# A change to a kernel

A Trainium2 kernel in raw Bass. Each change is traced through the code before it is run; then its result is given, and at the end why.

## The inputs

From the reference program:

~~~python
D_MODEL = 2048
BATCH = 1
SEQ = 512
DEPTH = 1
CHUNK = 64
N_MEM = 256
EPS = 1e-6
DSA_HEADS = 8
DSA_HEAD_DIM = 128
DSA_LATENT = 256
IDX_HEADS = 8
IDX_DIM = 64
TOPK_MAX = 256
Q_BLOCK = 128
ML_HEADS = 4
ML_QK_DIM = 128
ML_V_DIM = 256
CONV_W = 4
D_MIX = DSA_HEADS * DSA_HEAD_DIM + ML_HEADS * ML_V_DIM
IN_SIZES = (
    DSA_HEADS * DSA_HEAD_DIM,
    DSA_LATENT,
    IDX_HEADS * IDX_DIM,
    IDX_DIM,
    IDX_HEADS,
    ML_HEADS * ML_QK_DIM,
    ML_HEADS * ML_QK_DIM,
    ML_HEADS * ML_V_DIM,
    ML_HEADS,
    ML_HEADS,
    ML_HEADS * ML_V_DIM,
)
D_IN = sum(IN_SIZES)
X_HEADS = 4
X_HEAD_DIM = D_MODEL // X_HEADS
N_GROUPS = 4
EXP_PER_GROUP = 8
N_EXPERTS = N_GROUPS * EXP_PER_GROUP
TOPK_IN_GROUP = 2
D_EXPERT = 512
MOE_BLOCK = 128
kernel_name = "hybrid_dsa_mlstm_hiermoe_layer"
~~~

The reference program's inputs, by name, type and shape:

~~~text
x: float32 [1, 512, 2048]
mem: float32 [1, 256, 2048]
norm_mix_g: float32 [1, 2048]
w_in: float32 [1, 2048, 4944]
kv_norm_g: float32 [1, 256]
k_idx_norm_g: float32 [1, 64]
w_uk: float32 [1, 256, 8, 128]
w_uv: float32 [1, 256, 8, 128]
conv_w: float32 [1, 4, 1024]
conv_b: float32 [1, 1024]
gate_b: float32 [1, 8]
ml_norm_g: float32 [1, 1024]
w_out: float32 [1, 2048, 2048]
norm_x_g: float32 [1, 2048]
mem_norm_g: float32 [1, 2048]
w_cq: float32 [1, 2048, 2048]
w_ckv: float32 [1, 2048, 4096]
w_co: float32 [1, 2048, 2048]
norm_ffn_g: float32 [1, 2048]
w_group: float32 [1, 2048, 4]
b_group: float32 [1, 4]
w_router: float32 [1, 2048, 32]
b_router: float32 [1, 32]
w_gate: float32 [1, 32, 2048, 512]
w_up: float32 [1, 32, 2048, 512]
w_down: float32 [1, 32, 512, 2048]
final_norm_g: float32 [2048]
~~~

## The kernel

This version passes the check below. Parts that the changes do not touch are left out, as marked.

~~~python
from contextlib import ExitStack
import numpy as np
import concourse.bass as bass
from concourse import mybir
F32 = mybir.dt.float32
F32R = mybir.dt.float32r
I32 = mybir.dt.int32
U32 = mybir.dt.uint32
ALU = mybir.AluOpType
ACT = mybir.ActivationFunctionType
AX = mybir.AxisListType
P = 128
EPS = 1e-6
T, D = 512, 2048
TT = T // P
KT = D // P
# ... lines 17 to 27 left out
NE = G * EG
F = 512
FT = F // P
BLOCK = 64
MAX_MORE = (2 * T - 1) // BLOCK
# ... lines 33 to 40 left out
def layer(nc, x, mem, norm_mix_g, w_in, kv_norm_g, k_idx_norm_g, w_uk, w_uv, conv_w, conv_b, gate_b,
          ml_norm_g, w_out, norm_x_g, mem_norm_g, w_cq, w_ckv, w_co, norm_ffn_g, w_group, b_group,
          w_router, b_router, w_gate, w_up, w_down, final_norm_g, out):
    with ExitStack() as ctx:
        def at(name, shape, off_kb, dt=F32):
            return nc.alloc_sbuf_tensor_at(name, shape, dt, offset=BASE + int(off_kb * KB))
        def sem(name):
            return ctx.enter_context(nc.semaphore(name))
# ... lines 49 to 51 left out
        act_hi = at("act_hi", [P, KT, T], 32, F32R)
        act_lo = at("act_lo", [P, KT, T], 64, F32R)
# ... lines 54 to 86 left out
        x_q = at("x_q", [P, KT, T], 96)
        mem_in = at("mem_in", [P, MT, D], 64)
        mem_hi = at("mem_hi", [P, KT, N_MEM], 32, F32R)
        mem_lo = at("mem_lo", [P, KT, N_MEM], 48, F32R)
        mem_gain = at("mem_gain", [P, D], 174)
        mem_xs = [at(f"mem_xs{r}", [P, D], 182 + 8 * r) for r in range(2)]
        mem_junk = at("mem_junk", [P, D], 80)
        x_k = at("x_k", [P, KT, N_MEM], 168)
# ... lines 95 to 107 stand in the diff
        fin_gain = at("fin_gain", [P, D], 174)
        y_back = at("y_back", [P, 2, D], 96)
        xs_f = at("xs_f", [P, D], 128)
        fin_o = [at(f"fin_o{r}", [P, D], 112 + 8 * r) for r in range(2)]
# ... lines 112 to 118 left out
        ident = small("ident", [P, P])
# ... lines 120 to 136 left out
        psd = [ctx.enter_context(nc.psum_tensor(f"psd{m}", [P, 512], F32)) for m in range(4)]
        psx = [ctx.enter_context(nc.psum_tensor(f"psx{m}", [P, 512], F32)) for m in range(4)]
        low[0] = 198.0
        before = small("before", [P, P])
        ones_sq = small("ones_sq", [P, P])
        slot_none = small("slot_none", [2 * NB, BLOCK // 2 * 4], I32)
        slot_new = small("slot_new", [P, TT, 2, 4], I32)
        slots = small("slots", [BLOCK, NB, 4], I32)
        take_idx = small("take_idx", [BLOCK, 4], I32)
        put_idx = small("put_idx", [BLOCK, 4], I32)
# ... lines 147 to 152 left out
        more_i = small("more_i", [1, MAX_MORE + 1], I32)
# ... lines 154 to 196 left out
        slot_rows = nc.dram_tensor("slot_rows", (NB * BLOCK, 4), I32, kind="Internal").ap()
# ... lines 198 to 214 left out
        consts = sem("consts")
# ... lines 216 to 236 left out
            sem(s) for s in ("xl_done", "xl_max", "x_exp", "x_prob", "xt_done", "xt_out", "xo_done",
                             "xo_hi", "xo_lo"))
        r_land, r_done, r_chose, r_neg, r_exp, r_rank, r_row, none_land, slot_store, slot_land = (
# ... lines 240 to 250 stand in the diff
        h_store = [sem(f"h_store{r}") for r in range(2)]
        f_store = [sem(f"f_store{r}") for r in range(2)]
        fg_land = sem("fg_land")
        SEGS = [("misc", 1, MISC), ("head_t", 5, 512), ("head_n", 4, 512), ("out", 4, 512),
# ... lines 255 to 265 left out
        SEG_SRC = {
# ... lines 267 to 276 left out
        def wait_alone(eng, sem_, value, base_sem, base_value):
            if not isinstance(value, int):
                eng.compute_val(value)
            eng.wait_ge(base_sem, base_value)
            eng.wait_ge(sem_, value)
        @block.sync
        def _(sp):
            def piece(name, i, j, wait=True):
                src, c0 = SEG_SRC[name]
# ... lines 286 to 289 left out
                cols = slice(col, col + w) if isinstance(col, int) else bass.ds(col, w)
                sp.dma_start(w_raw[j % 4][:, :, 0:w], src[:, 2 * j:2 * j + 2, cols]).then_inc(w_land[j % 4], 16)
# ... lines 292 to 345 left out
            sp.dma_start(r_bias[:, G:G + NE], b_router[0:1, :].to_broadcast([P, NE])).then_inc(r_land, 16)
            sp.wait_ge(route_consts, 1)
            sp.dma_start(slot_rows.rearrange("(p n) c -> p (n c)", p=2 * NB), slot_none[:, :]).then_inc(none_land, 16)
# ... lines 349 to 387 stand in the diff
                if t >= 1:
                    sp.wait_ge(f_add, 2 * t)
                sp.dma_start(y_back[:, :, :], y_rows.rearrange("(k t p) d -> t p k d", k=2, p=P)[t]).then_inc(back_land, 16)
# ... lines 391 to 396 left out
        def _(pool):
            pool.memset(ident[:, :], 0.0).then_inc(pool_own, 1)
            pool.memset(ones_col[:, :], 1.0).then_inc(consts, 1)
            pool.wait_ge(pool_own, 1)
            pool.affine_select(out=ident[:, :], in_=ident[:, :], compare_op=ALU.not_equal, fill=1.0, base=0,
                               pattern=[[-1, P]], channel_multiplier=1).then_inc(consts, 1)
# ... lines 403 to 420 left out
            pool.iota(iota_m[:, :], [[BLOCK, 8]], base=BLOCK, channel_multiplier=0,
# ... lines 422 to 433 left out
            pool.memset(xg[:, :], 0.0).then_inc(xg_zero, 1)
            pool.wait_ge(none_land, 16)
            pool.wait_ge(r_row, 1)
            for t in range(TT):
                for k in range(2):
                    pool.indirect_dma_start(
                        out=slot_rows[:, :], out_offset=bass.IndirectOffsetOnAxis(ap=row_i[:, t, k:k + 1], axis=0),
                        in_=slot_new[:, t, k, :], in_offset=None,
                        bounds_check=NB * BLOCK - 1, oob_is_err=False).then_inc(slot_store, 16)
# ... lines 443 to 445 left out
            col = lambda b: bass.ds(b, 1) if not isinstance(b, int) else slice(b, b + 1)
            def take(b):
                if not (isinstance(b, int) and b == 0):
                    pool.wait_ge(xg_turned, b)
                pool.tensor_copy(take_idx[:, :], slots[:, col(b), :].rearrange("s b c -> s (b c)")).then_inc(take_copied, 1)
                wait_alone(pool, take_copied, b + 1, slot_land, 16)
                pool.indirect_dma_start(
                    out=xg[:, :], out_offset=None, in_=h_rows[:, :],
                    in_offset=bass.IndirectOffsetOnAxis(ap=take_idx[:, 0:1], axis=0),
                    bounds_check=T - 1, oob_is_err=False).then_inc(xg_land, 16)
            def put(b):
                if not (isinstance(b, int) and b == 0):
                    wait_alone(pool, y_store, b * 16, slot_land, 16)
                pool.tensor_copy(put_idx[:, :], slots[:, col(b), :].rearrange("s b c -> s (b c)")).then_inc(put_copied, 1)
                pool.wait_ge(put_copied, b + 1)
                wait_alone(pool, y_out_a, b * 2 + 2, slot_land, 16)
                pool.wait_ge(y_out_d, b * 2 + 2)
                pool.indirect_dma_start(
                    out=y_rows[:, :], out_offset=bass.IndirectOffsetOnAxis(ap=put_idx[:, 1:2], axis=0),
                    in_=y_sb[:, :], in_offset=None,
                    bounds_check=2 * T - 1, oob_is_err=False).then_inc(y_store, 16)
            pool.wait_ge(xg_zero, 1)
# ... lines 468 to 475 left out
            n_more = pool.value_load(more_i[0:1, MAX_MORE:MAX_MORE + 1], min_val=0, max_val=MAX_MORE)
# ... lines 477 to 480 left out
            pool.wait_ge(y_store, n_more * 16 + 16 * NE)
            pool.sem_inc(experts_done, 1)
        @block.tensor
        def _(pe):
            def dense(name, mode, n_tok=512):
                base, n, w = first[name], SEG_N[name], SEG_W[name]
                hi, lo = (mem_hi, mem_lo) if name in ("k", "v") else (act_hi, act_lo)
                def one(i):
                    b = base + i
                    for j in range(8):
                        pe.wait_ge(lo_done, b * 8 + (j + 1))
                        for m in range(4):
                            for kk in range(2):
                                kt = 2 * j + kk
                                if kt == 0 and not (isinstance(b, int) and b == 0):
                                    pe.wait_ge(bank_free[m], b)
                                wh, wl = w_hi[j % 2][:, kk, :], w_lo[j % 2][:, kk, :]
                                if mode == "features":
                                    o = psd[m][:, 0:n_tok]
                                    c = slice(P * m, P * m + P)
                                    pairs = [(wh[:, c], hi[:, kt, 0:n_tok]), (wh[:, c], lo[:, kt, 0:n_tok]),
                                             (wl[:, c], hi[:, kt, 0:n_tok])]
                                elif mode == "tokens":
                                    o = psd[m][:, 0:w]
                                    c = slice(P * m, P * m + P)
                                    pairs = [(hi[:, kt, c], wh[:, 0:w]), (hi[:, kt, c], wl[:, 0:w]),
                                             (lo[:, kt, c], wh[:, 0:w])]
                                else:
                                    o = psd[m][:, 0:256]
                                    c = slice(P * (m // 2), P * (m // 2) + P)
                                    v = slice(256 * (m % 2), 256 * (m % 2) + 256)
                                    pairs = [(hi[:, kt, c], wh[:, v]), (hi[:, kt, c], wl[:, v]),
                                             (lo[:, kt, c], wh[:, v])]
                                for q, (a, c) in enumerate(pairs):
                                    ins = pe.matmul(o, a, c, start=(kt == 0 and q == 0), stop=(kt == KT - 1 and q == 2))
                                if kt == KT - 1:
# ... lines 517 to 535 left out
            pe.wait_ge(consts, 2)
# ... lines 537 to 575 left out
            for i in range(TT):
# ... lines 577 to 605 left out
                for h in range(DSA_H):
# ... lines 607 to 609 left out
                    if h % 4 == 3:
# ... lines 611 to 615 left out
                        for c in range(CT):
                            for k in range(i + 1):
                                ins = pe.matmul(psd[c][:, :], c_kv[:, k, P * c:P * c + P],
# ... lines 619 to 627 left out
                for g in range(2):
                    for h in range(4):
                        for c in range(CT):
                            hh = 4 * g + h
                            ins = pe.matmul(psd[2 + g][:, P * h:P * h + P], w_uv_s[:, c, DSA_D * hh:DSA_D * hh + DSA_D],
# ... lines 633 to 636 left out
            for g in range(2):
                for t in range(TT):
                    ins = pe.transpose(psx[g][0:ML_H, P * t:P * t + P],
                                       misc[:, t, MISC - 8 + 4 * g:MISC - 4 + 4 * g], ident[:, :])
                ins.then_inc(g_turned, 1)
            nr = (CONV + 1) * 8
            pe.transpose(psx[3][:, 0:nr], conv_rows[:, :], ident[0:nr, 0:nr]).then_inc(c_turned, 1)
            pe.wait_ge(g_sumd, 1)
            pe.wait_ge(g_em, 1)
            for t in range(TT):
                pe.transpose(psx[2][:, 4 * t:4 * t + 4], rows[4][:, P * t:P * t + P], ident[0:ML_H, 0:ML_H])
                ins = pe.transpose(psx[2][:, 16 + 4 * t:20 + 4 * t], rows[6][:, P * t:P * t + P], ident[0:ML_H, 0:ML_H])
# ... lines 649 to 652 left out
            for h in range(ML_H):
# ... lines 654 to 669 left out
                for i in range(TT):
                    o = psd[i // 2][:, 256 * (i % 2):256 * (i % 2) + 256]
# ... lines 672 to 674 left out
                    for j in range(i + 1):
                        ins = pe.matmul(psd[2 + h % 2][:, i:i + 1], p_ml[:, j, P * i:P * i + P], ones_col[:, :],
# ... lines 677 to 680 left out
            for f in range(8):
                if f >= 4:
                    pe.wait_ge(m_lo, f - 3)
                for t in range(TT):
                    ins = pe.transpose(psx[f % 4][:, P * t:P * t + P], hs[:, t, P * f:P * f + P], ident[:, :])
# ... lines 686 to 705 left out
            def x_turn(n):
# ... lines 707 to 709 left out
                for m in range(MT):
                    ins = pe.transpose(psx[2 + n % 2][:, P * m:P * m + P], xp[n % 2][:, P * m:P * m + P], ident[:, :])
                ins.then_inc(xt_done, 1)
            def x_values(h):
                pe.wait_ge(xt_out, TT * h + TT)
                for d in range(4):
                    if h:
                        pe.wait_ge(xo_lo, 4 * (h - 1) + d + 1)
                    for m in range(MT):
                        c = X_D * h + P * d
                        ins = pe.matmul(psd[d][:, :], x_v[:, m, c:c + P], xp_t[:, h % 2, m, :],
# ... lines 721 to 734 left out
            for t in range(TT):
                for kt in range(KT):
                    ins = pe.matmul(psx[t][:, 0:G + NE], h_t[:, kt, P * t:P * t + P], w_r[:, kt, :],
                                    start=(kt == 0), stop=(kt == KT - 1))
# ... lines 739 to 747 left out
            def turn_rows(b):
                wait_alone(pe, xg_land, b * 16 + 16, consts, 2)
                for k in range(KT):
# ... lines 751 to 777 stand in the diff
            turn_rows(1)
            down(0)
# ... lines 780 to 791 stand in the diff
            with pe.Fori(0, MAX_MORE) as b:
# ... lines 793 to 800 stand in the diff
            def split(name, i, j):
                b = first[name] + i
                w = SEG_W[name] if j < 8 else SEG_W[NEXT[name]] if SEG_N[name] == 1 or isinstance(i, int) else SEG_W[name]
# ... lines 804 to 808 left out
                act.activation(w_hi[j % 2][:, :, 0:w], w_raw[j % 4][:, :, 0:w], ACT.Copy).then_inc(hi_done, 1)
# ... lines 810 to 827 left out
            def norm(name, src, junk_, turned_out):
                n, base = NORM_N[name], NORM_AT[name]
                for t in range(n):
                    src_ready = src(t)
# ... lines 832 to 844 left out
            def turned_to(hi):
                def go(t, g):
                    act.activation(hi[:, 4 * g:4 * g + 4, P * t:P * t + P],
                                   psx[g][:, :].rearrange("p (k n) -> p k n", k=4), ACT.Copy).then_inc(n_hi, 1)
# ... lines 849 to 855 left out
            dense("misc", lambda i, m: act.activation(misc[:, m, :], psd[m][:, 0:MISC], ACT.Copy))
# ... lines 857 to 867 left out
            dense("head_t", lambda i, m: act.activation(proj_t[:, bass.ds(i * 4 + m, 1) if not isinstance(i, int) else
                                                               slice(4 * i + m, 4 * i + m + 1), :], psd[m][:, :], ACT.Copy))
            act.wait_ge(k_turned, 1)
            act.activation(c_kv_t[:, 0, :], psx[0][:, :], ACT.Copy).then_inc(k_out_a, 1)
            act.wait_ge(k_turned, 3)
            act.activation(k_idx_t[:, :], psx[2][:, :], ACT.Copy).then_inc(k_out_a, 1)
            for b in range(4):
                act.wait_ge(uk_turned, b + 1)
                act.activation(w_uk_t[:, 2 * b:2 * b + 2, :], psx[b][:, :].rearrange("p (h c) -> p h c", h=2),
                               ACT.Copy).then_inc(uk_out, 1)
# ... lines 878 to 884 left out
            def head_n_out(i, m):
                c = slice(512 * i, 512 * i + 512) if isinstance(i, int) else bass.ds(i * 512, 512)
                return act.activation(proj_n[:, m, c], psd[m][:, :], ACT.Copy)
            dense("head_n", head_n_out)
            for i in range(TT):
                for b in (0, 2):
# ... lines 891 to 893 left out
                    act.activation(q_abs[:, b // 2, 4 * (b % 2):4 * (b % 2) + 4, :],
                                   psx[b][:, :].rearrange("p (h q) -> p h q", h=4), ACT.Copy).then_inc(qa_out_a, 1)
                def exp(h):
                    n = 8 * i + h
                    act.wait_ge(lg_max, n + 1)
                    c = slice(n % 16, n % 16 + 1)
                    p = prob[h % 2][:, 0:P * (i + 1)]
                    act.activation(p, p, ACT.Exp, bias=head_neg[:, c], accum_out=head_sum[:, c]).then_inc(exp_done, 1)
                def turned(h):
# ... lines 903 to 906 left out
                    act.activation(prob_t[:, 0:i + 1, h % 4, :],
                                   psx[2 + h % 2][:, 0:P * (i + 1)].rearrange("p (k q) -> p k q", k=i + 1),
                                   ACT.Copy).then_inc(pt_out, 1)
                exp(0)
                for h in range(DSA_H):
# ... lines 912 to 914 left out
                    if h % 4 == 3:
# ... lines 916 to 919 left out
                        act.activation(o_lat[:, 0, 4 * g:4 * g + 4, :], psd[0][:, :].rearrange("p (h q) -> p h q", h=4),
                                       ACT.Copy).then_inc(ol_out_a, 1)
                for g in range(2):
                    act.wait_ge(o_done, 2 * i + g + 1)
                    act.activation(act_hi[:, 4 * g:4 * g + 4, P * i:P * i + P],
                                   psd[2 + g][:, :].rearrange("p (h q) -> p h q", h=4), ACT.Copy).then_inc(o_hi, 1)
# ... lines 926 to 931 left out
            for f in range(8):
                act.wait_ge(conv_done, f + 1)
                act.activation(qk_t[:, f, :], qk_t[:, f, :], ACT.Silu).then_inc(silu_done, 1)
# ... lines 935 to 946 left out
            for h in range(ML_H):
# ... lines 948 to 950 left out
                for i in range(TT):
                    act.activation(hs[:, i, ML_V * h:ML_V * h + ML_V], psd[i // 2][:, 256 * (i % 2):256 * (i % 2) + 256],
                                   ACT.Copy, scale=den_inv[:, i, h:h + 1]).then_inc(m_hs, 1)
# ... lines 954 to 960 left out
            for f in range(8):
                act.wait_ge(m_turned, f + 1)
                act.activation(act_hi[:, 8 + f, :], psx[f % 4][:, :], ACT.Copy).then_inc(m_hi, 1)
            dense("out", None)
            norm("x", lambda t: x_res[:, t, :], ffn_junk, turned_to(act_hi))
            dense("cq", lambda i, m: act.activation(x_q[:, slice(4 * i + m, 4 * i + m + 1) if isinstance(i, int) else
                                                        bass.ds(i * 4 + m, 1), :], psd[m][:, :], ACT.Copy))
            act.wait_ge(mem_land, 16)
            norm("mem", lambda t: mem_in[:, t, :], mem_junk, turned_to(mem_hi))
            dense("k", lambda i, m: act.activation(x_k[:, slice(4 * i + m, 4 * i + m + 1) if isinstance(i, int) else
                                                       bass.ds(i * 4 + m, 1), :], psd[m][:, 0:N_MEM], ACT.Copy))
            def v_out(i, m):
                c = 256 * (m % 2)
                c = slice(512 * i + c, 512 * i + c + 256) if isinstance(i, int) else bass.ds(i * 512 + c, 256)
                return act.activation(x_v[:, m // 2, c], psd[m][:, 0:256], ACT.Copy)
# ... lines 976 to 982 left out
            def x_turned(n):
# ... lines 984 to 987 left out
                act.activation(xp_t[:, h % 2, :, P * i:P * i + P],
                               psx[2 + n % 2][:, 0:2 * P].rearrange("p (m q) -> p m q", m=2), ACT.Copy).then_inc(xt_out, 1)
            x_soft(0)
            for n in range(X_H * TT):
# ... lines 992 to 994 left out
                if n % TT == TT - 1:
                    for d in range(4):
                        k = 4 * (n // TT) + d
                        act.wait_ge(xo_done, k + 1)
                        act.activation(act_hi[:, k, :], psd[d][:, :], ACT.Copy).then_inc(xo_hi, 1)
            dense("co", None)
            def h_out(t, g):
                if g % 2 == 0:
# ... lines 1003 to 1008 stand in the diff
                               accum_out=g_sum[:, t:t + 1]).then_inc(r_exp, 1)
            for t in range(TT):
                act.wait_ge(r_neg, 2)
# ... lines 1012 to 1024 stand in the diff
                    act.activation(y_sb[:, 512 * m:512 * m + 512], psd[m][0:BLOCK, :], ACT.Copy,
# ... lines 1026 to 1043 stand in the diff
                    act.wait_ge(f_sq, t)
                act.activation(xs_f[:, :], x_res[:, t, :], ACT.Square, accum_out=stats[:, 0, t:t + 1]).then_inc(f_sq, 1)
            root("fin", TT)
        @block.vector
        def _(dve):
# ... lines 1049 to 1053 left out
            def split(name, i, j):
                b = first[name] + i
                w = SEG_W[name] if j < 8 else SEG_W[NEXT[name]] if SEG_N[name] == 1 or isinstance(i, int) else SEG_W[name]
                dve.wait_ge(hi_done, b * 8 + (j + 1))
                dve.tensor_tensor(w_lo[j % 2][:, :, 0:w], w_raw[j % 4][:, :, 0:w], w_hi[j % 2][:, :, 0:w].bitcast(F32),
                                  ALU.subtract).then_inc(lo_done, 1)
# ... lines 1060 to 1090 left out
            def norm(name, src, dst, g, lo, n_gain):
# ... lines 1092 to 1095 left out
                def scale(t):
                    dve.scalar_tensor_tensor(dst[t % 2][:, :], src(t), stats[:, 2, t:t + 1], g[:, :], ALU.mult,
                                             ALU.mult).then_inc(n_xs, 1)
                scale(0)
                for t in range(n):
# ... lines 1101 to 1106 left out
                    for k in range(4):
                        q = 4 * (base + t) + k
                        if lo is not None:
                            hi_t, lo_t = lo
                            dve.wait_ge(n_hi, q + 1)
                            s = (slice(None), slice(4 * k, 4 * k + 4), slice(P * t, P * t + P))
                            dve.tensor_tensor(lo_t[s], psx[k][:, :].rearrange("p (k n) -> p k n", k=4),
                                              hi_t[s].bitcast(F32), ALU.subtract).then_inc(n_lo, 1)
# ... lines 1115 to 1119 left out
            def one_of(i, m):
                return slice(4 * i + m, 4 * i + m + 1) if isinstance(i, int) else bass.ds(i * 4 + m, 1)
# ... lines 1122 to 1124 left out
            dense("misc", lambda i, m: dve.tensor_copy(misc[:, m, :], psd[m][:, 0:MISC]))
            dve.wait_ge(k_sq, 8)
            rstd("kv", 8, 1.0 / DSA_C)
            dve.tensor_scalar(idx_w[:, :, :], misc[:, :, DSA_C + IDX_D:DSA_C + IDX_D + IDX_H],
                              float(IDX_H * IDX_D) ** -0.5, None, ALU.mult).then_inc(consts, 1)
# ... lines 1130 to 1137 left out
            dense("head_t", lambda i, m: dve.tensor_copy(proj_t[:, one_of(i, m), :], psd[m][:, :]))
            dve.wait_ge(k_turned, 2)
            dve.tensor_copy(c_kv_t[:, 1, :], psx[1][:, :]).then_inc(k_out_d, 1)
            dve.wait_ge(consts, 3)
# ... lines 1142 to 1165 left out
            dense("head_n", lambda i, m: dve.tensor_copy(
                proj_n[:, m, slice(512 * i, 512 * i + 512) if isinstance(i, int) else bass.ds(i * 512, 512)], psd[m][:, :]),
# ... lines 1168 to 1172 left out
            for i in range(TT):
# ... lines 1174 to 1181 left out
                def masked(h):
                    n = 8 * i + h
                    c = slice(n % 16, n % 16 + 1)
# ... lines 1185 to 1192 left out
                def normed(h):
                    n = 8 * i + h
                    c = slice(n % 16, n % 16 + 1)
# ... lines 1196 to 1200 left out
                for h in range(DSA_H):
# ... lines 1202 to 1204 left out
                    if h % 4 == 3:
# ... lines 1206 to 1209 left out
                        dve.tensor_copy(o_lat[:, 1, 4 * g:4 * g + 4, :],
                                        psd[1][:, :].rearrange("p (h q) -> p h q", h=4)).then_inc(ol_out_d, 1)
                for g in range(2):
                    dve.wait_ge(o_hi, 2 * i + g + 1)
                    a = (slice(None), slice(4 * g, 4 * g + 4), slice(P * i, P * i + P))
                    dve.tensor_tensor(act_lo[a], psd[2 + g][:, :].rearrange("p (h q) -> p h q", h=4),
                                      act_hi[a].bitcast(F32), ALU.subtract).then_inc(o_lo, 1)
# ... lines 1217 to 1223 left out
            dve.tensor_copy(pick_row[:, :, :], ident[0:ML_H, 0:ML_H].unsqueeze(2).to_broadcast([ML_H, ML_H, P])).then_inc(g_pick, 1)
# ... lines 1225 to 1227 left out
            link(dve.scalar_tensor_tensor(rows[1][:, :], rows[1][:, :], 0.0, rows[2][:, :], ALU.min, ALU.subtract))
            link(dve.tensor_tensor_scan(rows[3][:, :], r_ones[:, :], rows[1][:, :], 0.0, ALU.mult, ALU.add))
            link(dve.tensor_tensor(rows[4][:, :], rows[0][:, :], rows[3][:, :], ALU.subtract))
# ... lines 1231 to 1236 left out
            for f in range(8):
                src, dst = proj_t[:, 12 + f, :], qk_t[:, f, :]
                tap = lambda j: conv_t[:, 8 * j + f:8 * j + f + 1]
                link(dve.tensor_scalar(dst, src, tap(3), tap(4), ALU.mult, ALU.add))
                for j in (2, 1):
                    s = 3 - j
                    link(dve.scalar_tensor_tensor(dst[:, s:T], src[:, 0:T - s], tap(j), dst[:, s:T], ALU.mult, ALU.add))
                dve.scalar_tensor_tensor(dst[:, 3:T], src[:, 0:T - 3], tap(0), dst[:, 3:T], ALU.mult,
# ... lines 1245 to 1255 left out
            for h in range(ML_H):
                weigh(h)
                dve.wait_ge(m_pv, 4 * h + 4)
                den = psd[2 + h % 2][:, 0:TT]
# ... lines 1260 to 1266 left out
            for i in range(TT):
                for h in range(ML_H):
                    c = slice(ML_V * h, ML_V * h + ML_V)
# ... lines 1270 to 1272 left out
            for f in range(8):
                dve.wait_ge(m_hi, f + 1)
                dve.tensor_tensor(act_lo[:, 8 + f, :], psx[f % 4][:, :], act_hi[:, 8 + f, :].bitcast(F32),
                                  ALU.subtract).then_inc(m_lo, 1)
            def add_res(i, m):
                c = slice(512 * i, 512 * i + 512) if isinstance(i, int) else bass.ds(i * 512, 512)
                return dve.tensor_tensor(x_res[:, m, c], psd[m][:, :], x_res[:, m, c], ALU.add)
# ... lines 1280 to 1282 left out
            dense("cq", lambda i, m: dve.tensor_copy(x_q[:, one_of(i, m), :], psd[m][:, :]))
            dve.wait_ge(mem_land, 16)
            norm("mem", lambda t: mem_in[:, t, :], mem_xs, mem_gain, (mem_hi, mem_lo), 3)
            dense("k", lambda i, m: dve.tensor_copy(x_k[:, one_of(i, m), :], psd[m][:, 0:N_MEM]))
            def v_out(i, m):
                c = 256 * (m % 2)
                c = slice(512 * i + c, 512 * i + c + 256) if isinstance(i, int) else bass.ds(i * 512 + c, 256)
                return dve.tensor_copy(x_v[:, m // 2, c], psd[m][:, 0:256])
# ... lines 1291 to 1297 left out
            for n in range(X_H * TT):
# ... lines 1299 to 1304 left out
                if n % TT == TT - 1:
                    for d in range(4):
                        k = 4 * (n // TT) + d
                        dve.wait_ge(xo_hi, k + 1)
                        dve.tensor_tensor(act_lo[:, k, :], psd[d][:, :], act_hi[:, k, :].bitcast(F32),
                                          ALU.subtract).then_inc(xo_lo, 1)
            dense("co", add_res, banks=(0, 1, 2, 3))
# ... lines 1312 to 1317 stand in the diff
                dve.wait_ge(r_done, t + 1)
                link(dve.tensor_tensor(r_log[:, t, :], psx[t][:, 0:G + NE], r_bias[:, :], ALU.add))
                link(dve.tensor_copy(g_log8[:, t, 0:G], r_log[:, t, 0:G]))
# ... lines 1321 to 1355 left out
            link(dve.tensor_tensor(more_at[:, :], more_end[:, :], more[:, :], ALU.subtract))
# ... lines 1357 to 1361 left out
            dve.tensor_copy(more_i[:, :], more_f[:, :]).then_inc(more_done, 1)
            for src, dst in ((rank, pos), (more_at, pos_at)):
                for t in range(TT):
                    s = spread(src[:, t, :] if src is rank else src[:, :], [P, 2, NE], 1)
                    link(dve.tensor_tensor(picked[:, t, :, :], one_hot[:, t, :, :], s, ALU.mult))
                link(dve.tensor_reduce(dst[:, :, :], picked[:, :, :, :], AX.X, ALU.add))
# ... lines 1368 to 1373 left out
            link(dve.tensor_tensor(row_f[:, :, :], row_f[:, :, :], e_id[:, :, :], ALU.subtract))
# ... lines 1375 to 1377 left out
            link(dve.tensor_tensor(row_f[:, :, :], row_f[:, :, :], pos_q[:, :, :], ALU.subtract))
            link(dve.scalar_tensor_tensor(row_f[:, :, :], row_f[:, :, :], float(BLOCK), pos[:, :, :], ALU.mult, ALU.add))
            link(dve.tensor_copy(slot_new[:, :, :, 0:2], tok_f[:, :, :, :]))
# ... lines 1381 to 1395 stand in the diff
                    dve.tensor_scalar(y_sb[:, 512 * m:512 * m + 512], psd[m][0:BLOCK, :], put_idx[:, 2:3].bitcast(F32),
# ... lines 1397 to 1413 stand in the diff
                    dve.tensor_tensor(x_res[:, t, :], x_res[:, t, :], y_back[:, k, :], ALU.add).then_inc(f_add, 1)
                    dve.wait_ge(f_add, 2 * t + k + 1)
            dve.wait_ge(f_sq, TT)
# ... lines 1417 to 1423 left out
_INS = ["x", "mem", "norm_mix_g", "w_in", "kv_norm_g", "k_idx_norm_g", "w_uk", "w_uv", "conv_w", "conv_b", "gate_b",
        "ml_norm_g", "w_out", "norm_x_g", "mem_norm_g", "w_cq", "w_ckv", "w_co", "norm_ffn_g", "w_group", "b_group",
        "w_router", "b_router", "w_gate", "w_up", "w_down", "final_norm_g"]
# ... lines 1427 to 1449 left out
~~~

## The check

Each version is built for the chip and then run in the instruction-level simulator with its race detector on. The run must end, and the outputs must be finite and agree with the reference within bounds. A version can fail by a data race, a semaphore race, a deadlock, NaN or inf, wrong values, a read of memory that it has not written, or a refusal by the build. The simulator fills memory that was never written with NaN and refuses most reads of bytes that still belong to an earlier tile.

## Change 1, to the kernel above

~~~diff
--- before.py
+++ after.py
@@ -95,13 +95,18 @@
         x_v = at("x_v", [P, MT, D], 184)
         xp = [at(f"xp{r}", [P, N_MEM], 200 + r) for r in range(2)]
         xp_t = at("xp_t", [P, 2, MT, T], 128)
-        e_raw = [at(f"e_raw{r}", [P, 2048], 8 * r) for r in range(12)]
+        e_raw = [at(f"e_raw{r}", [P, 2048], 8 * r) for r in range(6)]
+        e_hi = [at(f"e_hi{r}", [P, 2048], 48 + 8 * r, F32R) for r in range(3)]
+        e_lo = [at(f"e_lo{r}", [P, 2048], 72 + 8 * r, F32R) for r in range(3)]
         h_t = at("h_t", [P, KT, T], 96)
         xg = at("xg", [BLOCK, D], 96)
         y_sb = at("y_sb", [BLOCK, D], 104)
-        xg_t = at("xg_t", [P, KT, BLOCK], 112)
-        he_g = at("he_g", [P, FT, BLOCK], 116)
-        he = at("he", [P, FT, BLOCK], 117)
+        xt_hi = at("xt_hi", [P, KT, BLOCK], 112, F32R)
+        xt_lo = at("xt_lo", [P, KT, BLOCK], 116, F32R)
+        he_g = at("he_g", [BLOCK, F], 120)
+        he = at("he", [BLOCK, F], 122)
+        he_hi = at("he_hi", [P, FT, BLOCK], 124, F32R)
+        he_lo = at("he_lo", [P, FT, BLOCK], 125, F32R)
         ffn_xs = [at(f"ffn_xs{r}", [P, D], 182 + 8 * r) for r in range(2)]
         ffn_junk = at("ffn_junk", [P, D], 128)
         w_r = at("w_r", [P, KT, G + NE], 168)
@@ -240,11 +245,12 @@
             sem(s) for s in ("r_land", "r_done", "r_chose", "r_neg", "r_exp", "r_rank",
                              "r_row", "none_land", "slot_store", "slot_land"))
         more_done, route_consts = sem("more_done"), sem("route_consts")
-        e_land = [sem(f"e_land{r}") for r in range(12)]
-        e_used = sem("e_used")
-        xg_zero, xg_land, xg_turned, xg_out = sem("xg_zero"), sem("xg_land"), sem("xg_turned"), sem("xg_out")
-        he_silu, he_done, y_out_a, y_out_d, y_store = (sem(s) for s in (
-            "he_silu", "he_done", "y_out_a", "y_out_d", "y_store"))
+        e_land = [sem(f"e_land{r}") for r in range(6)]
+        e_hi_done, e_lo_done, e_used = sem("e_hi_done"), sem("e_lo_done"), sem("e_used")
+        xg_zero, xg_land, xg_turned, xt_high, xg_out = (sem(s) for s in (
+            "xg_zero", "xg_land", "xg_turned", "xt_high", "xg_out"))
+        he_silu, he_done, he_turned, he_split_a, he_split_d, y_out_a, y_out_d, y_store = (sem(s) for s in (
+            "he_silu", "he_done", "he_turned", "he_split_a", "he_split_d", "y_out_a", "y_out_d", "y_store"))
         take_copied, put_copied, put_used, experts_done = (sem(s) for s in (
             "take_copied", "put_copied", "put_used", "experts_done"))
         back_land, f_add, f_sq, f_out = (sem(s) for s in ("back_land", "f_add", "f_sq", "f_out"))
@@ -349,39 +355,41 @@
             stream("co")
             sp.wait_ge(bank_done[3], blocks)
             def expert_piece(e, r):
+                one_e = slice(e, e + 1) if isinstance(e, int) else bass.ds(e, 1)
                 if r < 8:
-                    w = (w_gate, w_up)[r % 2][0]
-                    q = r // 2
-                    src = w[bass.ds(e, 1) if not isinstance(e, int) else slice(e, e + 1)].rearrange(
-                        "e (p k) f -> p (e k) f", k=KT)[:, 4 * q:4 * q + 4, :]
-                    dst = e_raw[r][:, :].rearrange("p (k f) -> p k f", k=4)
+                    w, q = (w_gate, w_up)[r // 4][0], r % 4
+                    src = w[one_e].rearrange("e (p k) f -> p (e k) f", k=KT)[:, 4 * q:4 * q + 4, :]
+                    dst = e_raw[r % 6][:, :].rearrange("p (k f) -> p k f", k=4)
                 else:
-                    w = w_down[0]
-                    src = w[bass.ds(e, 1) if not isinstance(e, int) else slice(e, e + 1)].rearrange(
-                        "e f d -> (e f) d")[P * (r - 8):P * (r - 7), :]
-                    dst = e_raw[r][:, :]
-                sp.dma_start(dst, src).then_inc(e_land[r], 16)
+                    src = w_down[0][one_e].rearrange("e f d -> (e f) d")[P * (r - 8):P * (r - 7), :]
+                    dst = e_raw[r % 6][:, :]
+                sp.dma_start(dst, src).then_inc(e_land[r % 6], 16)
+            def expert(b, e):
+                for r in range(12):
+                    sp.wait_ge(e_lo_done, b * 12 + (r - 5))
+                    expert_piece(e, r)
             def store_rows(t):
                 sp.wait_ge(n_xs, NORM_AT["ffn"] + t + 1)
                 sp.dma_start(h_rows[t * P:(t + 1) * P, :], ffn_xs[t % 2][:, :]).then_inc(h_store[t % 2], 16)
-            for r in range(12):
+            for r in range(6):
                 expert_piece(0, r)
-                if r % 2 == 1 and r < 8:
-                    store_rows(r // 2)
+                if r < TT:
+                    store_rows(r)
+            for r in range(6, 9):
+                sp.wait_ge(e_lo_done, r - 5)
+                expert_piece(0, r)
             sp.wait_ge(slot_store, 16 * 2 * TT)
             sp.dma_start(slots[:, :, :], slot_rows.rearrange("(b s) c -> s b c", s=BLOCK)).then_inc(slot_land, 16)
+            for r in range(9, 12):
+                sp.wait_ge(e_lo_done, r - 5)
+                expert_piece(0, r)
             with sp.Fori(1, NE) as e:
-                for r in range(12):
-                    sp.wait_ge(e_used, e * 12 + (r - 11))
-                    expert_piece(e, r)
+                expert(e, e)
             sp.wait_ge(more_done, 1)
             n_more = sp.value_load(more_i[0:1, MAX_MORE:MAX_MORE + 1], min_val=0, max_val=MAX_MORE)
             with sp.Fori(0, MAX_MORE) as b:
                 with sp.If(n_more > b):
-                    e = sp.value_load(more_i[0:1, bass.ds(b, 1)], min_val=0, max_val=NE - 1)
-                    for r in range(12):
-                        sp.wait_ge(e_used, b * 12 + (12 * (NE - 1) + r + 1))
-                        expert_piece(e, r)
+                    expert(b + NE, sp.value_load(more_i[0:1, bass.ds(b, 1)], min_val=0, max_val=NE - 1))
             sp.wait_ge(experts_done, 1)
             sp.dma_start(fin_gain[:, :], final_norm_g.rearrange("(a d) -> a d", a=1).to_broadcast([P, D])).then_inc(fg_land, 16)
             for t in range(TT):
@@ -751,27 +759,37 @@
                     ins = pe.transpose(psx[2 + k // 8][:, BLOCK * (k % 8):BLOCK * (k % 8) + BLOCK],
                                        xg[:, k:D:KT], ident[0:BLOCK, 0:BLOCK])
                 ins.then_inc(xg_turned, 1)
+            def passes(o, x_hi, x_lo, w_hi_, w_lo_, start, stop):
+                pe.matmul(o, x_hi, w_hi_, start=start, stop=False)
+                pe.matmul(o, x_hi, w_lo_, start=False, stop=False)
+                return pe.matmul(o, x_lo, w_hi_, start=False, stop=stop)
             def gate_up(b):
                 pe.wait_ge(xg_out, b * 2 + 2)
-                for q in range(4):
-                    for u in range(2):
-                        r = 2 * q + u
-                        pe.wait_ge(e_land[r], b * 16 + 16)
-                        for k in range(4):
-                            for f in range(FT):
-                                c = 256 * u + BLOCK * f
-                                ins = pe.matmul(psx[0][:, c:c + BLOCK],
-                                                e_raw[r][:, 512 * k + P * f:512 * k + P * f + P], xg_t[:, 4 * q + k, :],
-                                                start=(q == 0 and u == 0 and k == 0 and f == 0),
-                                                stop=(q == 3 and k == 3), skip_group_check=True)
-                        ins.then_inc(e_used, 1)
+                for r in range(8):
+                    u, q = r // 4, r % 4
+                    pe.wait_ge(e_lo_done, b * 12 + (r + 1))
+                    for k in range(4):
+                        c = slice(512 * k, 512 * k + 512)
+                        ins = passes(psx[u][0:BLOCK, :], xt_hi[:, 4 * q + k, :], xt_lo[:, 4 * q + k, :],
+                                     e_hi[r % 3][:, c], e_lo[r % 3][:, c], q == 0 and k == 0, q == 3 and k == 3)
+                    ins.then_inc(e_used, 1)
             def down(b):
-                pe.wait_ge(he_done, b + 1)
+                wait_alone(pe, he_done, b + 1, consts, 2)
                 for f in range(FT):
-                    pe.wait_ge(e_land[8 + f], b * 16 + 16)
+                    ins = pe.transpose(psx[0][:, BLOCK * f:BLOCK * f + BLOCK], he[:, P * f:P * f + P], ident[0:BLOCK, 0:BLOCK])
+                ins.then_inc(he_turned, 1)
+                if not (isinstance(b, int) and b == 0):
+                    pe.wait_ge(y_out_a, b * 2)
+                    pe.wait_ge(y_out_d, b * 2)
+                pe.wait_ge(he_split_a, b + 1)
+                pe.wait_ge(he_split_d, b + 1)
+                for f in range(FT):
+                    r = 8 + f
+                    pe.wait_ge(e_lo_done, b * 12 + (r + 1))
                     for m in range(4):
-                        ins = pe.matmul(psd[m][0:BLOCK, :], he[:, f, :], e_raw[8 + f][:, 512 * m:512 * m + 512],
-                                        start=(f == 0), stop=(f == FT - 1))
+                        c = slice(512 * m, 512 * m + 512)
+                        ins = passes(psd[m][0:BLOCK, :], he_hi[:, f, :], he_lo[:, f, :], e_hi[r % 3][:, c],
+                                     e_lo[r % 3][:, c], f == 0, f == FT - 1)
                     ins.then_inc(e_used, 1)
             turn_rows(0)
             gate_up(0)
@@ -780,12 +798,8 @@
             with pe.Fori(1, NE - 1) as b:
                 gate_up(b)
                 turn_rows(b + 1)
-                pe.wait_ge(y_out_a, b * 2)
-                pe.wait_ge(y_out_d, b * 2)
                 down(b)
             gate_up(NE - 1)
-            pe.wait_ge(y_out_a, 2 * (NE - 1))
-            pe.wait_ge(y_out_d, 2 * (NE - 1))
             down(NE - 1)
             pe.wait_ge(more_done, 1)
             n_more = pe.value_load(more_i[0:1, MAX_MORE:MAX_MORE + 1], min_val=0, max_val=MAX_MORE)
@@ -793,8 +807,6 @@
                 with pe.If(n_more > b):
                     turn_rows(b + NE)
                     gate_up(b + NE)
-                    pe.wait_ge(y_out_a, b * 2 + 2 * NE)
-                    pe.wait_ge(y_out_d, b * 2 + 2 * NE)
                     down(b + NE)
         @block.scalar
         def _(act):
@@ -1003,6 +1015,13 @@
                     act.activation(h_t[:, 4 * g:4 * g + 4, P * t:P * t + P],
                                    psx[g][:, :].rearrange("p (k n) -> p k n", k=4), ACT.Copy).then_inc(n_hi, 1)
             norm("ffn", lambda t: x_res[:, t, :], ffn_junk, h_out)
+            def e_split(b, r):
+                act.wait_ge(e_land[r % 6], b * 32 + (r // 6 + 1) * 16)
+                if not (isinstance(b, int) and b == 0 and r < 3):
+                    act.wait_ge(e_used, b * 12 + (r - 2))
+                act.activation(e_hi[r % 3][:, :], e_raw[r % 6][:, :], ACT.Copy).then_inc(e_hi_done, 1)
+            for r in range(3):
+                e_split(0, r)
             for t in range(TT):
                 act.wait_ge(r_neg, 1)
                 act.activation(g_exp[:, t, :], r_log[:, t, 0:G], ACT.Exp, bias=neg_m[:, 0, t:t + 1],
@@ -1012,13 +1031,24 @@
                 act.activation(e_exp[:, t, :], e_log[:, t, :], ACT.Exp, bias=neg_m[:, 1, t:t + 1]).then_inc(r_exp, 1)
             def rows_out(b):
                 act.wait_ge(xg_turned, b + 1)
-                if not (isinstance(b, int) and b == 0):
-                    act.wait_ge(e_used, b * 12 - 4)
-                act.activation(xg_t[:, 0:8, :], psx[2][:, :].rearrange("p (k s) -> p k s", k=8), ACT.Copy).then_inc(xg_out, 1)
-            def hidden(b):
-                act.wait_ge(e_used, b * 12 + 8)
-                act.activation(he_g[:, :, :], psx[0][:, 0:256].rearrange("p (f s) -> p f s", f=FT), ACT.Silu).then_inc(he_silu, 1)
-            def y_out(b):
+                for k in range(2):
+                    act.activation(xt_hi[:, 8 * k:8 * k + 8, :], psx[2 + k][:, :].rearrange("p (k s) -> p k s", k=8),
+                                   ACT.Copy).then_inc(xt_high, 1)
+            def expert(b, ahead):
+                for r in range(3, 7):
+                    e_split(b, r)
+                act.wait_ge(e_used, b * 12 + 4)
+                act.activation(he_g[:, :], psx[0][0:BLOCK, :], ACT.Silu).then_inc(he_silu, 1)
+                for r in range(7, 10):
+                    e_split(b, r)
+                act.wait_ge(he_turned, b + 1)
+                act.activation(he_hi[:, :, :], psx[0][:, 0:FT * BLOCK].rearrange("p (f s) -> p f s", f=FT),
+                               ACT.Copy).then_inc(he_split_a, 1)
+                e_split(b, 10)
+                if ahead:
+                    rows_out(b + 1)
+                for r in range(11, 15 if ahead else 12):
+                    e_split(b, r)
                 act.wait_ge(put_copied, b + 1)
                 act.wait_ge(e_used, b * 12 + 12)
                 for m in (0, 2):
@@ -1026,18 +1056,16 @@
                                    scale=put_idx[:, 2:3].bitcast(F32)).then_inc(y_out_a, 1)
             rows_out(0)
             with act.Fori(0, NE - 1) as b:
-                hidden(b)
-                rows_out(b + 1)
-                y_out(b)
-            hidden(NE - 1)
-            y_out(NE - 1)
+                expert(b, True)
+            expert(NE - 1, False)
             act.wait_ge(more_done, 1)
             n_more = act.value_load(more_i[0:1, MAX_MORE:MAX_MORE + 1], min_val=0, max_val=MAX_MORE)
             with act.Fori(0, MAX_MORE) as b:
                 with act.If(n_more > b):
+                    for r in range(3):
+                        e_split(b + NE, r)
                     rows_out(b + NE)
-                    hidden(b + NE)
-                    y_out(b + NE)
+                    expert(b + NE, False)
             for t in range(TT):
                 act.wait_ge(f_add, 2 * t + 2)
                 if t:
@@ -1312,6 +1340,12 @@
             norm("ffn", lambda t: x_res[:, t, :], ffn_xs, gain, None, 4)
             def spread(ap, shape, axis):
                 return ap.unsqueeze(axis).to_broadcast(shape)
+            def e_split(b, r):
+                dve.wait_ge(e_hi_done, b * 12 + (r + 1))
+                dve.tensor_tensor(e_lo[r % 3][:, :], e_raw[r % 6][:, :], e_hi[r % 3][:, :].bitcast(F32),
+                                  ALU.subtract).then_inc(e_lo_done, 1)
+            for r in range(3):
+                e_split(0, r)
             dve.wait_ge(r_land, 64)
             dve.wait_ge(route_consts, 2)
             for t in range(TT):
@@ -1381,15 +1415,24 @@
             link(dve.tensor_copy(slot_new[:, :, :, 2].bitcast(F32), gate[:, :, :]))
             dve.tensor_copy(row_i[:, :, :], row_f[:, :, :]).then_inc(r_row, 1)
             def rows_out(b):
-                dve.wait_ge(xg_turned, b + 1)
-                if not (isinstance(b, int) and b == 0):
-                    dve.wait_ge(e_used, b * 12 - 4)
-                dve.tensor_copy(xg_t[:, 8:16, :], psx[3][:, :].rearrange("p (k s) -> p k s", k=8)).then_inc(xg_out, 1)
-            def hidden(b):
+                for k in range(2):
+                    dve.wait_ge(xt_high, b * 2 + (k + 1))
+                    dve.tensor_tensor(xt_lo[:, 8 * k:8 * k + 8, :], psx[2 + k][:, :].rearrange("p (k s) -> p k s", k=8),
+                                      xt_hi[:, 8 * k:8 * k + 8, :].bitcast(F32), ALU.subtract).then_inc(xg_out, 1)
+            def expert(b, ahead):
+                for r in range(3, 10):
+                    e_split(b, r)
                 dve.wait_ge(he_silu, b + 1)
-                dve.tensor_tensor(he[:, :, :], psx[0][:, 256:512].rearrange("p (f s) -> p f s", f=FT), he_g[:, :, :],
-                                  ALU.mult).then_inc(he_done, 1)
-            def y_out(b):
+                dve.wait_ge(e_used, b * 12 + 8)
+                dve.tensor_tensor(he[:, :], psx[1][0:BLOCK, :], he_g[:, :], ALU.mult).then_inc(he_done, 1)
+                dve.wait_ge(he_split_a, b + 1)
+                dve.tensor_tensor(he_lo[:, :, :], psx[0][:, 0:FT * BLOCK].rearrange("p (f s) -> p f s", f=FT),
+                                  he_hi[:, :, :].bitcast(F32), ALU.subtract).then_inc(he_split_d, 1)
+                e_split(b, 10)
+                if ahead:
+                    rows_out(b + 1)
+                for r in range(11, 15 if ahead else 12):
+                    e_split(b, r)
                 dve.wait_ge(put_copied, b + 1)
                 dve.wait_ge(e_used, b * 12 + 12)
                 for m in (1, 3):
@@ -1397,17 +1440,15 @@
                                       None, ALU.mult).then_inc(y_out_d, 1)
             rows_out(0)
             with dve.Fori(0, NE - 1) as b:
-                hidden(b)
-                rows_out(b + 1)
-                y_out(b)
-            hidden(NE - 1)
-            y_out(NE - 1)
+                expert(b, True)
+            expert(NE - 1, False)
             n_more = dve.value_load(more_i[0:1, MAX_MORE:MAX_MORE + 1], min_val=0, max_val=MAX_MORE)
             with dve.Fori(0, MAX_MORE) as b:
                 with dve.If(n_more > b):
+                    for r in range(3):
+                        e_split(b + NE, r)
                     rows_out(b + NE)
-                    hidden(b + NE)
-                    y_out(b + NE)
+                    expert(b + NE, False)
             for t in range(TT):
                 dve.wait_ge(back_land, 16 * (t + 1))
                 for k in range(2):
~~~

### Trace

1. Hunks in order.
- SBUF map: `e_raw` drops from 12 slots to 6 (0 to 48 KB). New are `e_hi` (48 to 72), `e_lo` (72 to 96), `xt_hi`/`xt_lo` (112 to 120), `he_g`/`he` as [64, 512] (120 to 124), `he_hi`/`he_lo` (124 to 126).
- Semaphores: `e_land` 12 to 6; new `e_hi_done`, `e_lo_done`, `xt_high`, `he_turned`, `he_split_a`, `he_split_d`.
- SP: pieces reordered (gate 0 to 3, up 4 to 7, down 8 to 11), slot reuse gated by `e_lo_done`, the `slots` load placed between pieces 8 and 9.
- PE: three-pass F32R matmuls, gate in `psx[0]`, up in `psx[1]`, `he` transposed into `psx[0]`, y_out waits moved into `down`.
- ACT and DVE: `e_split`, split `rows_out`, merged `expert`.

2. Space. Does anything overlap? `xt_hi` is 16·64·4 = 4096 B, ending at 116; `xt_lo` ends at 120. `he_g` and `he` are 512·4 = 2048 B each, ending at 122 and 124. `he_hi` and `he_lo` are 4·64·4 = 1024 B each, ending at 126. All lie inside the old `h_t` range 96 to 128. Weight buffers still end at 96. Semaphores: six fewer `e_land`, six new names, net zero.

3. First writes over older tenants. `e_hi`/`e_lo` lie within the ranges of `act_hi`/`act_lo` (32 to 96), which the co matmuls read. SP passes `sp.wait_ge(bank_done[3], blocks)` before piece 0, ACT waits `e_land[0]` before `e_hi[0]`, and DVE waits `e_hi_done` before `e_lo[0]`. The chain orders both writes. `xt_hi` overlies `h_t`, last read by the router matmuls; ACT waits `xg_turned`, incremented by a later PE transpose. The Trainium skill's TensorE page says that matmuls start and complete in program order, so those reads are over.

4. Raw slots. Piece 6 overwrites slot 0: SP waits `e_lo_done` ≥ 1, the subtract of piece 0. That subtract waited for `e_hi_done`, so both readers are finished. Expert 1, r=0: 12−5 = 7, piece 6 of expert 0, the last tenant of slot 0. Expert 31, r=11: 372+6 = 378, that expert's piece 5 being the 378th. Extra block b=0 uses number NE: r=0 needs 384−5 = 379, piece 6 of expert 31. Counts fit.

5. Landing counts. Each `e_land` gets 32 per expert. r=3: b·32+16; r=9: b·32+32; look-ahead r=12: b·32+48 = (b+1)·32+16, slot 0, the next expert's piece 0. Can a later transfer fill an earlier count? Piece r+6 is issued only after the split of piece r, hence after its full 16. No.

6. Split slots. ACT writes `e_hi[r % 3]` after `e_used` ≥ b·12+r−2, which is piece r−3 consumed. r=3 needs 1, r=11 needs 9, r=14 needs 12. `e_lo` inherits this through `e_hi_done`. PE reads after `e_lo_done` ≥ b·12+r+1, which implies both halves. 12 is divisible by 3 and 6, so slot numbers carry across experts.

7. Startup: can SP block? Pieces 0 to 5 need nothing from experts; `store_rows(0..3)` waits only on the ffn norm. Pieces 6 to 8 need `e_lo_done` 1 to 3, supplied by the three splits placed before routing. SP then waits `slot_store`, driven by DVE routing and Pool, neither of which needs piece 9. After `slot_land`, take(0) feeds `turn_rows(0)` and `rows_out(0)`. Pieces 9 to 11 need splits 3 to 5, whose splits need `e_used` 1 to 3 from gate_up(0). No cycle.

8. Steady state, expert 0. ACT splits 3 to 6 against `e_used` 1 to 4; PE consumes 0 to 3 with `e_lo_done` 1 to 4. Silu at `e_used` 4 reads `psx[0]` while PE fills `psx[1]`, another bank. Splits 7 to 9 need `e_used` 5 to 7. DVE does 3 to 9, waits `he_silu` 1 and `e_used` 8, and writes `he`. PE does `turn_rows(1)`, then waits `he_done` 1, transposes and increments `he_turned`. ACT writes `he_hi`, DVE subtracts after `he_split_a`, and PE waits for both. Pieces 8 and 9 are already split. ACT split 10 needs 8; `rows_out(1)` needs `xg_turned` 2, already issued before `down(0)`. Split 11 needs 9, splits 12 to 14 need 10, 11, 12, all from `down(0)`. SP supplies pieces 12 to 14 at `e_lo_done` 7, 8, 9. Nothing waits backwards.

9. Middle and end. At b=5, `down` waits `y_out_a` ≥ 10, five experts of two; ACT reached that at the end of expert 4. At b=31 `ahead` is False and splits stop at 11. An extra block first splits 0 to 2, with r=0 needing `e_used` ≥ 384−2, then goes on as before. Pool's loop (468 to 475) is left out, but PE keeps turn_rows(b+1) before down(b), and both engines keep rows_out(b+1) before the y output of b.

10. Banks. Is `psx[0]` shared at once? Gate group, silu read, transposes (after `he_done`, which followed `he_silu`), ACT read, DVE read after `he_split_a`, next gate only after `he_split_d`: strictly serial. `psx[1]` is rewritten by up(b+1), after PE saw `he_done` b+1. `psx[2]`/`psx[3]`: DVE reads bank k only after `xt_high` b·2+k+1, while ACT may be on the other bank. PE rewrites them after `xg_out` b·2+2, which follows both reads.

11. Removed waits. The old `rows_out` had `e_used` ≥ b·12−4 to protect the transposed rows. It is gone; ACT's `e_split(b, 10)` waits `e_used` ≥ b·12+8 before rows_out(b+1), and DVE waits the same value itself. The protection stands. The extra blocks wait `e_used` through splits 0 to 2.

12. Small buffers. `he_g` rewritten: DVE's read precedes `he_done`, then `he_turned`, which ACT waited. `he` rewritten by DVE: PE's transposes precede `he_turned`, `he_split_a`, waited by DVE. `he_hi`/`he_lo` rewritten: both engines waited `e_used` b·12+12 of the previous block. No consecutive pair on ACT or DVE reads what the same engine just wrote.

13. Layout and legality. Rows `p*16+k` of the weights sit in partition p, matching `xg[:, k:D:KT]`. Gate output is [64, 512], exactly one bank; `start` is set only at q=0, k=0, first pass. The transpose of `he[:, P*f:...]` gives [128, 64], F index P·f+p, matching down rows `P*(r-8)`. F32R operands on both sides are written as F32R, with `bitcast(F32)` on subtract inputs, as in the dense path. DVE instructions take at most one PSUM input, all starting at partition 0. Dropping x_lo·w_lo is a second-order term, and routing still uses `h_t` in F32.

14. Reuse afterwards. `y_back` and `fin_o` overwrite 96 to 128; SP waits `experts_done`, Pool that waits every `y_store`, which follows both y outputs and so all `down` matmuls. Closed.

15. Weighing. No fault was found. The riskiest access is the write of `e_hi` slots over data PE may still read, closed by `act.wait_ge(e_used, b * 12 + (r - 2))`; next is the three-way use of `psx[0]`, closed by `pe.wait_ge(he_split_d, b + 1)`. What remains is the unseen Pool loop and the builder's handling of more computed wait values. The forecast is a pass.

Verdict before the run: it passes the check (chance of passing: 87 in 100).

### Result

The version passed the check.

## Why change 1 passed

A near version deadlocked:

~~~text
DeadlockException: Deadlock detected!
simulate(): machine quiescent with 55 timeline(s) still parked — deadlock:
  core 0 I-1253: parked on SemWait { wait: SyncWait { sync_type: semaphore, id: 206, ant_name: Some("r_row"), wait_mode: sem_ge_imm, wait_value: Some(1), wait_reg: None }, receive_overhead_ns: 8 }
  core 0 I-4513: parked on SemWait { wait: SyncWait { sync_type: semaphore, id: 202, ant_name: Some("r_chose"), wait_mode: sem_ge_imm, wait_value: Some(1), wait_reg: None }, receive_overhead_ns: 29 }
[cut]
~~~

From that version to this one:

~~~diff
--- before.py
+++ after.py
@@ -1016,11 +1016,4 @@
                                    psx[g][:, :].rearrange("p (k n) -> p k n", k=4), ACT.Copy).then_inc(n_hi, 1)
             norm("ffn", lambda t: x_res[:, t, :], ffn_junk, h_out)
-            for t in range(TT):
-                act.wait_ge(r_neg, 1)
-                act.activation(g_exp[:, t, :], r_log[:, t, 0:G], ACT.Exp, bias=neg_m[:, 0, t:t + 1],
-                               accum_out=g_sum[:, t:t + 1]).then_inc(r_exp, 1)
-            for t in range(TT):
-                act.wait_ge(r_neg, 2)
-                act.activation(e_exp[:, t, :], e_log[:, t, :], ACT.Exp, bias=neg_m[:, 1, t:t + 1]).then_inc(r_exp, 1)
             def e_split(b, r):
                 act.wait_ge(e_land[r % 6], b * 32 + (r // 6 + 1) * 16)
@@ -1028,4 +1021,13 @@
                     act.wait_ge(e_used, b * 12 + (r - 2))
                 act.activation(e_hi[r % 3][:, :], e_raw[r % 6][:, :], ACT.Copy).then_inc(e_hi_done, 1)
+            for r in range(3):
+                e_split(0, r)
+            for t in range(TT):
+                act.wait_ge(r_neg, 1)
+                act.activation(g_exp[:, t, :], r_log[:, t, 0:G], ACT.Exp, bias=neg_m[:, 0, t:t + 1],
+                               accum_out=g_sum[:, t:t + 1]).then_inc(r_exp, 1)
+            for t in range(TT):
+                act.wait_ge(r_neg, 2)
+                act.activation(e_exp[:, t, :], e_log[:, t, :], ACT.Exp, bias=neg_m[:, 1, t:t + 1]).then_inc(r_exp, 1)
             def rows_out(b):
                 act.wait_ge(xg_turned, b + 1)
@@ -1053,6 +1055,4 @@
                     act.activation(y_sb[:, 512 * m:512 * m + 512], psd[m][0:BLOCK, :], ACT.Copy,
                                    scale=put_idx[:, 2:3].bitcast(F32)).then_inc(y_out_a, 1)
-            for r in range(3):
-                e_split(0, r)
             rows_out(0)
             with act.Fori(0, NE - 1) as b:
~~~

The easiest place to break was the start of the expert phase, where routing and the first weight splits share ACT and DVE. DVE runs `e_split(0, r)` for three pieces before its first routing line, and each waits `dve.wait_ge(e_hi_done, b * 12 + (r + 1))`, that is 1, 2 and 3. Only ACT's `e_split` raises `e_hi_done`. This version puts those three ACT splits before `act.wait_ge(r_neg, 1)`. They need only `e_land` of slots 0 to 2; once past `sp.wait_ge(bank_done[3], blocks)`, SP issues those pieces with no wait beyond `n_xs` of the ffn norm, which ends on DVE before its splits.

In the near version DVE was the same, but ACT had both exp loops first. ACT waited for `r_neg`; the first exp loop reads `r_log`, which DVE writes after its splits. DVE waited for `e_hi_done`, which ACT would raise only after the exps. Neither could move. The message shows I-1253 parked on `r_row` 1, raised at the end of DVE's routing, and I-4513 on `r_chose` 1. Both are likely victims; the pair itself is not in the printed part. The code gives the rule: two in-order engine streams must meet their mutual waits in a compatible order. The later `e_used`, `he_split_a` and `he_split_d` waits also run forward in the passing order.

On a chip. No chip run of this version is shown, and a pass in the simulator leaves that open.

The trace in hindsight. The forecast was right. Step 7 decided the startup and step 8 the steady state. Step 7 says the splits are "placed before routing" and supply `e_lo_done` 1 to 3, which is true, but it never sets ACT's `r_neg` wait against DVE's `e_hi_done` wait, the one order that the near version broke. Step 15 names the `e_hi` slot reuse as the riskiest access instead. Recounted values such as 379, 378 and the `e_used` needs 10, 11 and 12 stand; Step 9 leaned on the left-out Pool loop; the pass settles that doubt and the doubt about computed wait values, in the simulator only.

To carry over. When paired work on two engines is hoisted ahead of a phase in which they also wait on each other, list both streams in order and check that neither waits for something the other issues only after its own blocked wait.
